# A change to a kernel

A Trainium2 kernel in raw Bass. Each change is traced through the code before it is run; then its result is given, and at the end why.

## The inputs

From the reference program:

~~~python
D_MODEL = 2048
BATCH = 1
SEQ = 256
DEPTH = 1
GRID_W = 64
CTX_LEN = 256
EPS = 1e-6
N_BRANCH = 3
N_MOD = 6
N_HEADS = 16
N_KV_HEADS = 4
HEAD_DIM = 128
GROUP = N_HEADS // N_KV_HEADS
ROPE_PAIRS = HEAD_DIM // 4
ROPE_THETA = 10000.0
Q_BLOCK = 128
Q_WIDTH = N_HEADS * HEAD_DIM
KV_WIDTH = N_KV_HEADS * HEAD_DIM
LRU_WIDTH = D_MODEL
LRU_BLOCKS = 16
LRU_BLOCK = LRU_WIDTH // LRU_BLOCKS
LRU_CONV = 4
LRU_C = 8.0
SC_WIDTH = D_MODEL
SC_CONV = 3
PEER_HEADS = 8
PEER_NKEYS = 128
PEER_EXPERTS = PEER_NKEYS * PEER_NKEYS
PEER_QDIM = 256
PEER_TOPK = 16
PEER_BLOCK = 64
IN_SPLITS = (Q_WIDTH, KV_WIDTH, KV_WIDTH, LRU_WIDTH, LRU_WIDTH, SC_WIDTH, SC_WIDTH, SC_WIDTH, N_BRANCH * D_MODEL)
IN_WIDTH = Q_WIDTH + 2 * KV_WIDTH + 2 * LRU_WIDTH + 3 * SC_WIDTH + N_BRANCH * D_MODEL
kernel_name = 'hybrid_dit_gqa_rglru_shortconv_peer'
~~~

The reference program's inputs, by name, type and shape:

~~~text
x: float32 [1, 256, 2048]
c: float32 [1, 2048]
ctx: float32 [1, 256, 2048]
c_ctx: float32 [2048]
w_mod: float32 [1, 2048, 12288]
b_mod: float32 [1, 12288]
norm_mix: float32 [1, 2048]
norm_ffn: float32 [1, 2048]
w_in: float32 [1, 2048, 19456]
q_norm: float32 [1, 128]
k_norm: float32 [1, 128]
lru_conv_w: float32 [1, 4, 2048]
lru_conv_b: float32 [1, 2048]
lru_wa: float32 [1, 2, 16, 128, 128]
lru_ba: float32 [1, 2, 2048]
lru_wx: float32 [1, 2, 16, 128, 128]
lru_bx: float32 [1, 2, 2048]
lru_lambda: float32 [1, 2, 2048]
sc_conv_w: float32 [1, 3, 2048]
sc_conv_b: float32 [1, 2048]
w_o_attn: float32 [1, 2048, 2048]
w_o_lru: float32 [1, 2048, 2048]
w_o_sc: float32 [1, 2048, 2048]
w_out: float32 [1, 2048, 2048]
peer_wq: float32 [1, 2048, 2048]
peer_k1: float32 [1, 8, 128, 128]
peer_k2: float32 [1, 8, 128, 128]
peer_u: float32 [1, 16384, 2048]
peer_v: float32 [1, 16384, 2048]
~~~

## The kernel

This version passes the check below. Parts that the changes do not touch are left out, as marked.

~~~python
import numpy as np
import concourse.bass as bass
from concourse import mybir
from contextlib import ExitStack
F32 = mybir.dt.float32
F32R = mybir.dt.float32r
U32 = mybir.dt.uint32
ALU = mybir.AluOpType
ACT = mybir.ActivationFunctionType
AX = mybir.AxisListType
P = 128
D = 2048
KT = D // P
T = 256
CW = 256
HK = KT // 2
NCH = D // CW
HEADS, KVH, HD = 16, 4, 128
GRID_W = 64
ROPE_PAIRS = HD // 4
EPS = 1e-6
LRU_TAPS, SC_TAPS = 4, 3
PH, NKEYS, TOPK = 8, 128, 16
EXPERTS = NKEYS * NKEYS
RING = 4
PIECE = HK // 2
SPLITS = 4
AHEAD = 5
TINY = 1e-30
LOW = -3.0e38
GELU_A, GELU_S = 0.044715, 2.0 * (2.0 / np.pi) ** 0.5
SCALE = float(HD) ** -0.5
MOD_H = 2 * 2 * NCH
LRU0 = MOD_H
OUT0 = LRU0 + 4 * NCH
KV0 = OUT0 + 4 * NCH
Q0 = KV0 + 8
OUT1 = Q0 + 2 * NCH
SC0 = OUT1 + 4 * NCH
OUT2 = SC0 + 6 * NCH
WO0 = OUT2 + 4 * NCH
WQ0 = WO0 + 2 * NCH
HALVES = WQ0 + 2 * PH
MT = 4 * D // P
PCOLS, _at = {}, 0
for _name, _n in (("c", 2 * KT), ("b_mod", 2 * KT), ("norm_mix", KT), ("q_norm", 1), ("k_norm", 1),
                  ("lru_w", LRU_TAPS * KT), ("lru_b", KT), ("ba", 2 * KT), ("bx", 2 * KT), ("lam", 2 * KT),
                  ("sc_w", SC_TAPS * KT), ("sc_b", KT)):
    PCOLS[_name] = (_at, _n)
    _at += _n
PW = _at
CC = {"ident": (0, P), "rot": (P, P), "cos": (2 * P, T), "sin": (2 * P + T, T), "iota": (2 * P + 2 * T, TOPK)}
CCW = 2 * P + 2 * T + TOPK
class Steps:
    def __init__(self, sem, names, primed=False):
        self.sem, self.names, self.ahead, self.next = sem, list(names), len(names) if primed else 0, 0
        assert len(set(self.names)) == len(self.names)
    def inc(self, name):
        assert self.names[self.next % len(self.names)] == name, (name, self.names[self.next % len(self.names)])
        self.next += 1
        return self.sem, 1
    def at(self, i, name):
        return self.sem, i * len(self.names) + (self.ahead + self.names.index(name) + 1)
ARENA = 212800
def build(nc, a_stream, a_params, a_consts, a_x, a_ctx, a_gates, a_crow, a_wmod, a_bmod, a_gffn, a_keys, a_u, a_v, out):
    ctx = ExitStack()
    with ctx:
        m_dram = nc.dram_tensor("m_rows", [4, D], F32, kind="Internal").ap()
        m_flat = m_dram.rearrange("r (c n) -> (r c) n", n=P)
        x2_dram = nc.dram_tensor("x2_rows", [2, P, D], F32, kind="Internal").ap()
        def sem(name):
            return ctx.enter_context(nc.semaphore(name))
        OFF = -(-nc.sbuf_base // 32) * 32
        ctx.enter_context(nc.sbuf_tensor("arena", [P, ARENA // 4 + 8], F32))
        def sb(name, offset, shape, dt=F32):
            size = int(np.prod(shape[1:])) * 4
            assert offset % 32 == 0 and offset + size <= ARENA, (name, offset, size)
            return nc.alloc_sbuf_tensor_at(name, shape, dt, offset=OFF + offset)
        HB = HK * CW * 4
        W = [sb(f"w{s}", s * HB, [P, HK, CW]) for s in range(RING)]
        R_SPLIT = RING * HB
# ... lines 82 to 92 stand in the diff
        y = sb("y", R_Y, [P, KT, T])
        R_E = 180224
        R_C = 204800
        par = sb("par", R_C, [P, PW])
        con = sb("con", R_C + 1312, [P, CCW])
        R_D = R_C + 1312 + CCW * 4
        ones = sb("ones", R_D, [P, P])
        sT = sb("sT", R_D + 512, [P, KT, 2])
        mcol = sb("mcol", R_D + 640, [P, 2 * KT, 2])
        cof = sb("cof", R_D + 896, [P, 2, 2 * KT])
        tiny = sb("tiny", R_D + 1152, [P, 2])
        def pc(name, i=0, n=1):
            return par[:, PCOLS[name][0] + i:PCOLS[name][0] + i + n]
        ident = con[:, 0:P]
        rotm = con[:, P:2 * P]
        cosT = con[:, 2 * P:2 * P + T]
        sinT = con[:, 2 * P + T:2 * P + 2 * T]
        iota = con[:, 2 * P + 2 * T:CCW]
        xs = sb("xs", R_BR, [P, 4, D])
        xT = sb("xT", R_Y, [P, KT, 4 * P])
        junk = sb("junk", R_SPLIT, [P, D])
        ssq = sb("ssq", R_SPLIT + 8192, [P, 4])
        rin0 = sb("rin0", R_SPLIT + 8224, [P, 4])
        sig0 = sb("sig0", R_SPLIT + 8256, [P, 2 * KT])
        mrow = sb("mrow", R_SPLIT + 16384, [P, 2 * D])
        lm = [sb(f"lm{i}", R_SPLIT + 8448 + 128 * i, [P, 2 * KT]) for i in range(6)]
        o = R_Y
        wg = sb("wg", o, [P, 2, 4, P]); o += 4096
        pad = sb("pad", o, [P, 2, 2, T + LRU_TAPS - 1]); o += 4160
        ub = sb("ub", o, [P, 2, 2 * T]); o += 4096
        tt_ = sb("tt", o, [P, 2, 2 * T]); o += 4096
        aa = sb("aa", o, [P, 2, 2 * T]); o += 4096
        sq = sb("sq", o, [P, 2, 2 * T]); o += 4096
        iu = sb("iu", o, [P, 2, 2 * T]); o += 4096
        hf = sb("hf", o, [P, 2 * T]); o += 2048
        hb = sb("hb", o, [P, 2 * T]); o += 2048
        gp = sb("gp", o, [P, 2 * T]); o += 2048
        gl = sb("gl", o, [P, 2 * T]); o += 2048
        hs = sb("hs", o, [P, T]); o += 1024
        sg0 = sb("sg0", R_C - 2048, [P, 2 * T])
        assert o <= R_C - 2048
        sg = sb("sg", R_E, [P, 2 * T])
        zt = sb("zt", R_E + 2048, [P, 2 * T])
        mr = [sb(f"mr{i}", R_E + 4096 + i * 8192, [P, D]) for i in range(2)]
        srow = sb("srow", R_HC + 16384, [P, D])
        ssig = sb("ssig", R_HC + 24576, [P, D])
        brow = sb("brow", R_D + 1216, [P, P])
        mrows = sb("mrows", R_D + 1728, [P, P])
        mcols = sb("mcols", R_D + 2240, [P, MT])
        kT = sb("kT", R_E, [P, KVH, 2 * T])
        vT = sb("vT", R_E + 8192, [P, 4, KVH * HD])
        o = R_HC
        kS = sb("kS", o, [P, 2 * T]); o += 2048
        vS = sb("vS", o, [P, 4, HD]); o += 2048
        nsq = sb("nsq", o, [P, 2 * T]); o += 2048
        nri = sb("nri", o, [P, 2 * T]); o += 2048
        qn = sb("qn", o, [P, 2 * T]); o += 2048
        rt1 = sb("rt1", o, [P, 2 * T]); o += 2048
        rt2 = sb("rt2", o, [P, 2 * T]); o += 2048
        qr = sb("qr", o, [P, 2, 2 * T]); o += 4096
# ... lines 153 to 159 stand in the diff
        cb = sb("cb", R_HC + 6176, [P, 2 * T])
# ... lines 161 to 179 stand in the diff
        rep = sb("rep", o, [P, 2 * NKEYS]); o += 1024
        cand = sb("cand", o, [P, TOPK, TOPK]); o += 1024
        crep = sb("crep", o, [P, TOPK, TOPK]); o += 1024
        oh = sb("oh", o, [P, TOPK, TOPK]); o += 1024
        dg = sb("dg", o, [P, 4, P]); o += 2048
        tv = sb("tv", o, [P, 2, TOPK]); o += 128
        ti = sb("ti", o, [P, 2, TOPK], U32); o += 128
        tif = sb("tif", o, [P, 2, TOPK]); o += 128
        ts_ = sb("ts_", o, [P, TOPK]); o += 64
        tp = sb("tp", o, [P, TOPK], U32); o += 64
        tph = sb("tph", o, [P, 2, TOPK], U32); o += 128
        tpf = sb("tpf", o, [P, 2, TOPK]); o += 128
        te = sb("te", o, [P, 2, TOPK]); o += 128
        tn = sb("tn", o, [P, 8]); o += 32
        idx = sb("idx", o, [P, 2, 2, TOPK], U32); o += 256
        gate = sb("gate", o, [P, 2, TOPK]); o += 128
        dot = sb("dot", o, [P, 2, TOPK]); o += 128
        gw = sb("gw", o, [P, TOPK]); o += 64
        gs = sb("gs", o, [P, TOPK]); o += 64
        wt = sb("wt", o, [P, 2, TOPK]); o += 128
        assert o <= R_C, o
        fst = sb("fst", R_D + 1184, [P, 8])
        junk2 = sb("junk2", R_BR + 16384, [P, D])
        ps = ctx.enter_context(nc.psum_tensor("ps", [P, 8, 2 * T], F32))
        arrived = [sem(f"arrived{s}") for s in range(RING)]
        piece_used = sem("piece_used")
        hi_done, lo_done = sem("hi_done"), sem("lo_done")
        apart_count = [sem("apart_dve"), sem("apart_pool")]
        par_in, xs_in = sem("par_in"), sem("xs_in")
        wg_in, x2_in, m_in = sem("wg_in"), sem("x2_in"), sem("m_in")
        mr_in = [sem("mr_in0"), sem("mr_in1")]
        crow_in, brow_in, m_stored = sem("crow_in"), sem("brow_in"), sem("m_stored")
        rows_in = sem("rows_in")
        keys_in, x2_stored, last_in, stored = sem("keys_in"), sem("x2_stored"), sem("last_in"), sem("stored")
        u_in = [sem(f"u_in{i}") for i in range(NU)]
        v_in = [sem(f"v_in{i}") for i in range(NV)]
        A0 = Steps(sem("act_start"), ["sig", "ez"] + [f"ss{i}" for i in range(4)] + ["rt"])
        V0_ = Steps(sem("dve_start"), ["ones", "tiny", "eps", "st", "neg", "abs", "z2", "rz", "s", "s2", "q0"]
                    + [f"q{i}" for i in range(1, 8)] + ["s1", "mx", "sp", "c4", "c8", "rin"] + [f"xn{i}" for i in range(4)]
                    + [f"xT{k}" for k in range(KT)])
        PM = Steps(sem("pe_mod"), ["rows"])
        AH = Steps(sem("act_h"), [f"{w}{k}" for k in range(KT) for w in ("c", "x")])
        P0 = Steps(sem("pe_start"), [f"xT{k}" for k in range(KT)])
        VM = Steps(sem("dve_mod"), ["m0", "m1"], primed=True)
        LAG = 2
        VH = Steps(sem("dve_h"), ["col", "b", "sc"] + [w for k in range(KT + LAG) for w in
                   [f"{w}{k}" for w in "cx" if k < KT] + [f"lo_{w}{k - LAG}" for w in "cx" if k >= LAG]])
        PL = Steps(sem("pe_lru"), [f"g{b}{d}{w}" for b in (0, 1) for d in (0, 1) for w in "ri"], primed=True)
        AD = Steps(sem("act_pad"), ["pad0", "pad1"], primed=True)
        AL = Steps(sem("act_lru"), ["gq"] + [w for b in (0, 1) for w in
                   [f"{w}{b}" for w in ("r0_", "i0_", "r1_", "i1_", "t0_", "t1_", "e0_", "e1_", "sq")] + ([] if b else ["gs"])], primed=True)
        VT = Steps(sem("dve_taps"), [f"tap{b}{k}" for b in (0, 1) for k in range(4)], primed=True)
        VL = Steps(sem("dve_lru"), [w for b in (0, 1) for w in [f"{w}{b}" for w in ("iu", "rc", "n1", "n2")] + ([] if b else ["gp", "gx"])
                   + [f"{w}{b}" for w in ("a", "dq", "dr", "sf", "sc", "sx", "hs")] + ([] if b else ["gl"])
                   + [f"{w}{b}" for w in ("ly", "bh", "bl")]], primed=True)
        VZ = Steps(sem("dve_pad"), ["lru", "sc"])
        AO = [Steps(sem(f"act_out{b}"), ["sg"], primed=True) for b in range(3)]
        VO = [Steps(sem(f"dve_out{b}"), ["z"] + ["ya"] * (b > 0) + ["yh", "yl"] * (b == 2), primed=True) for b in range(3)]
        VC = Steps(sem("dve_products"), ["p0", "p1"], primed=True)
        AC = Steps(sem("act_silu"), ["sig"])
        VY = Steps(sem("dve_silu"), ["s"])
        PT = Steps(sem("pe_mrows"), ["t"])
        VB = Steps(sem("dve_mrows"), ["b"])
        VK = Steps(sem("dve_kv"), ["v0", "v1", "v2", "v3"] + [f"{w}{h}" for h in range(KVH)
                   for w in ("rc", "kn", "kc", "t1", "t2", "kr")])
        AK = Steps(sem("act_kv"), [f"{w}{h}" for h in range(KVH) for w in ("sq", "rt")])
        PK = Steps(sem("pe_kv"), [f"{w}{h}" for h in range(KVH) for w in ("ss", "rot")])
        SB = (4, 5, 2)
        units = [(c, hh, qt) for c in (0, 1) for hh in (0, 1) for qt in (0, 1)]
        def of_half(name, units_, c):
            return [f"{name}{c}{hh}{qt}" for hh, qt in (divmod(n, 2) for n in units_)]
        PN = Steps(sem("pe_qnorm"), ["ss", "rot"], primed=True)
        AN = Steps(sem("act_qnorm"), ["sq", "rt"], primed=True)
        VN = Steps(sem("dve_qnorm"), ["rc", "qn", "t1", "t2", "qr"], primed=True)
        PQ = Steps(sem("pe_q"), [w for c in (0, 1) for w in
                   of_half("s", (0, 1, 2), c) + of_half("t", (0,), c) + of_half("s", (3,), c) + of_half("t", (1,), c) + [f"o{c}0"]
                   + of_half("t", (2, 3), c) + [f"o{c}1"]], primed=True)
        AQ = Steps(sem("act_q"), [w for c in (0, 1) for w in
                   of_half("ex", (0, 1, 2), c) + of_half("pt", (0,), c) + of_half("ex", (3,), c) + of_half("pt", (1, 2, 3), c)], primed=True)
        two_steps = lambda a, b, n, c: of_half(a, (n,), c) + of_half(b, (n,), c)
        VQ = Steps(sem("dve_q"), [w for c in (0, 1) for w in
                   two_steps("mx", "nm", 0, c) + two_steps("mx", "nm", 1, c) + two_steps("rs", "pn", 0, c)
                   + two_steps("mx", "nm", 2, c) + two_steps("rs", "pn", 1, c) + two_steps("mx", "nm", 3, c)
                   + two_steps("rs", "pn", 2, c) + [f"av{c}0", f"al{c}0"] + two_steps("rs", "pn", 3, c) + [f"av{c}1", f"al{c}1"]],
                   primed=True)
        staged = sem("staged")
        AS = Steps(sem("act_sc"), ["cg0", "cg1"], primed=True)
        VS = Steps(sem("dve_sc"), [w for i in (0, 1) for w in [f"cu{i}"] + [f"k{k}{b}_{i}" for k in range(SC_TAPS) for b in (0, 1)] + [f"{w}{i}" for w in ("bg", "bh", "bl")]], primed=True)
        VW = Steps(sem("dve_wout"), [f"{w}{c}{t}" for c in (0, 1) for t in (0, 1) for w in ("m", "a")], primed=True)
        VF = Steps(sem("dve_ffn"), ["g1", "rc0"] + [f"{w}{t}{half}" for half in (0, 1) for t in (0, 1) for w in ("hm", "ha")] + ["acc0"])
        AF = Steps(sem("act_ffn"), ["ss0", "ss1", "rt"] + [f"hT{k}" for k in range(KT)])
        PF = Steps(sem("pe_ffn"), [f"hT{k}" for k in range(KT)])
        PR = Steps(sem("pe_route"), ["s0", "s1"])
        AR = Steps(sem("act_queries"), ["q"])
        AX_ = Steps(sem("act_gates"), ["ex0", "ex1"])
        top = [f"{w}{s}" for s in (0, 1) for w in ("ma", "ia", "mr", "mb", "ib")]
        VR = Steps(sem("dve_route"), [w + f"_{t}" for t in (0, 1) for w in top + ["cand", "ma2", "ia2", "mr2", "mb2", "ib2",
                   "fi", "nm", "hi", "lo", "fp", "o1", "p1", "e1", "o2", "p2", "e2", "idx", "rg", "gt"]])
        AG = Steps(sem("act_gelu"), ["sg0", "sg1"])
        AE = Steps(sem("act_experts"), [f"dg{t}{k}" for t in (0, 1) for k in range(TOPK)], primed=True)
        VE = Steps(sem("dve_experts"), [w for t in (0, 1) for w in [f"d{t}{k}" for k in range(TOPK)]
                   + [f"{w}{t}" for w in ("g1", "g2", "g3", "g4", "w")]], primed=True)
        VA = Steps(sem("dve_adds"), ["ac0", "ac1"], primed=True)
        PE_ = Steps(sem("pe_experts"), [f"v{t}{k}" for t in (0, 1) for k in range(TOPK)], primed=True)
        VX = Steps(sem("dve_last"), ["m0", "o0", "m1", "o1"])
        PRIMED_V = [VM, VT, VL, VC] + VO + [VN, VQ, VS, VW, VE, VA]
        PRIMED_A = [AD, AL] + AO + [AN, AQ, AS, AE]
        PRIMED_P = [PL, PN, PQ, PE_]
        block = ctx.enter_context(nc.Block())
        def apart(engine):
            engine.sem_inc(apart_count[engine is nc.gpsimd], 1)
        @block.sync
        def _(sp):
            for s in range(RING):
                sp.dma_start(W[s][:, :, :], a_stream[s].rearrange("p (k n) -> p k n", n=CW)).then_inc(arrived[s], 16)
            def load(i, s):
                sp.dma_start(W[s][:, :, :], a_stream[bass.ds(i * RING + s, 1), :, :].rearrange("o p (k n) -> (o p) k n", n=CW))\
                    .then_inc(arrived[s], 16)
            def by_pe(i0, i1):
                with sp.Fori(i0, i1) as i:
                    for s in range(RING):
                        sp.wait_ge(piece_used, i * (2 * RING) + 2 * (s - RING + 1))
                        load(i, s)
            by_pe(1, LRU0 // RING + 1)
            with sp.Fori(LRU0 // RING + 1, WQ0 // RING + 1) as i:
                for s in range(RING):
                    sp.wait_ge(lo_done, i * (2 * RING) + 2 * (s - RING + 1 - LRU0))
                    load(i, s)
            by_pe(WQ0 // RING + 1, HALVES // RING)
            for t in (0, 1):
                sp.wait_ge(*VX.at(0, f"o{t}"))
                sp.dma_start(out[t], acc[:, t, :]).then_inc(stored, 16)
            sp.wait_ge(stored, 32)
        @block.tensor
        def _(pe):
            for st_ in PRIMED_P:
                pe.sem_inc(st_.sem, st_.ahead)
            mm = nc.tensor.matmul
            def pieces(first, turn, per, p0, n):
                for p in range(p0, p0 + n):
                    pe.wait_ge(lo_done, turn * per + 2 * (first - LRU0) + p + 1)
                    yield (p - p0) * PIECE, wh[p % SPLITS], wl[p % SPLITS]
            def proj(first, turn, p0, outs, moving, per=8, part=range(4)):
                for p in part:
                    (k0, hi, lo), = pieces(first, turn, per, p0 + p, 1)
                    for kk in range(PIECE):
                        k = p * PIECE + kk
                        started = set()
                        for blk in (0, 1):
                            cols = slice(blk * P, (blk + 1) * P)
                            for w, parts in ((hi, (0, 1)), (lo, (0,))):
                                for i, src in enumerate(moving):
                                    bank, c0 = outs(blk, i)
                                    for part_ in parts:
                                        last = mm(ps[:, bank, c0:c0 + T], w[:, kk, cols], src[part_][:, k, :],
# ... lines 335 to 340 stand in the diff
                    for kk in range(PIECE):
                        k = p * PIECE + kk
                        for t, (src, tile) in enumerate(still):
                            out_, first_in_bank = outs(t)
                            cols = slice(tile * P, (tile + 1) * P)
                            mm(out_, src[0][:, k, cols], hi[:, kk, :], start=(k == 0 and first_in_bank), stop=False, skip_group_check=True)
                            mm(out_, src[0][:, k, cols], lo[:, kk, :], start=False, stop=False, skip_group_check=True)
                            last = mm(out_, src[1][:, k, cols], hi[:, kk, :], start=False, stop=(k == KT - 1), skip_group_check=True)
                    last.then_inc(piece_used, 1)
            def mod_turns(i0, i1):
                with pe.Fori(i0, i1) as i:
                    for c in (0, 1):
                        pe.wait_ge(*VM.at(i - 1, f"m{c}"))
                        for q in (0, 1):
                            s = 2 * c + q
                            pe.wait_ge(arrived[s], i * 16 + 16)
                            for kk in range(HK):
                                k = q * HK + kk
                                last = mm(ps[0:2, c, 0:CW], sT[:, k, :], W[s][:, kk, :], start=(k == 0), stop=(k == KT - 1))
                            last.then_inc(piece_used, 2)
            pe.wait_ge(*V0_.at(0, "st"))
            mod_turns(0, MOD_H // 8)
            pe.wait_ge(par_in, 32)
            for k in range(KT):
                if k == 0:
                    pe.wait_ge(*V0_.at(0, "xn3"))
                if k >= 4:
                    pe.wait_ge(*V0_.at(0, f"xT{k - 4}"))
                for t in range(4):
                    last = nc.tensor.transpose(ps[:, 4 + k % 4, t * P:(t + 1) * P], xs[:, t, k * P:(k + 1) * P], ident)
                last.then_inc(*P0.inc(f"xT{k}"))
            mod_turns(MOD_H // 8, MOD_H // 4)
            pe.wait_ge(*VM.at(MOD_H // 4 - 1, "m1"))
            for i in range(2 * KT):
                last = nc.tensor.transpose(ps[:, 2, 2 * i:2 * i + 2], mrow[0:2, i * P:(i + 1) * P], ident[0:2, 0:2])
# ... lines 376 to 382 stand in the diff
                    pe.wait_ge(*(AL.at(j, "e1_0") if b else AL.at(j - 1, "e1_1")))
                    pe.wait_ge(*(VL.at(j, "iu0") if b else VL.at(j - 1, "iu1")))
                    for d in (0, 1):
                        for w in (0, 1):
                            mm(ps[:, 3 + 2 * w + d, :], wg[:, b, 2 * d + w, :], ub[:, b, :], start=True, stop=True)\
                                .then_inc(*PL.inc(f"g{b}{d}{'ri'[w]}"))
                pe.wait_ge(*VL.at(j - 1, "gl"))
                proj(LRU0, j, 4, lambda blk, i: (2, blk * T), (hx,))
                pe.wait_ge(wg_in, j * 16 + 16)
# ... lines 392 to 398 stand in the diff
            lru_turn(NCH - 1, False)
            def out_section(n, h0):
                with pe.Fori(0, NCH) as j:
                    pe.wait_ge(*AO[n].at(j - 1, "sg"))
                    proj(h0, j, 0, lambda blk, i: (0, blk * T), (hx,))
                    if n == 0:
                        pe.wait_ge(*VL.at(NCH - 1, "bl1"))
                        pe.wait_ge(*VO[n].at(j - 1, "z"))
                    elif n == 1:
                        pe.wait_ge(*VQ.at(KVH - 1, "al11"))
                        pe.wait_ge(*VO[n].at(j - 1, "z"))
                    else:
                        pe.wait_ge(*VS.at(NCH // 2 - 1, "bl1"))
                        pe.wait_ge(*VO[n].at(j - 1, "z"))
                    proj(h0, j, 4, lambda blk, i: (1, blk * T), (br,))
# ... lines 414 to 420 stand in the diff
            def q_piece(turn, p):
                proj(Q0, turn, p // 4 * 4, lambda blk, i: (p // 4 % 2, blk * T), (hx,), part=(p % 4,))
            def k_ss(h):
                pe.wait_ge(*AK.at(0, f"sq{h}"))
                pe.wait_ge(*VK.at(0, "v3"))
                mm(ps[:, 4 + 2 * (h % 2), :], ones[:, :], nsq[:, :], start=True, stop=True).then_inc(*PK.inc(f"ss{h}"))
            def k_rot(h):
                pe.wait_ge(*VK.at(0, f"kn{h}"))
                mm(ps[:, 5 + 2 * (h % 2), 0:T], rotm, qn[:, T:2 * T], start=True, stop=True).then_inc(*PK.inc(f"rot{h}"))
            def q_ss(u):
                pe.wait_ge(*AN.at(u, "sq"))
                pe.wait_ge(*VN.at(u - 1, "t2"))
                mm(ps[:, 3, :], ones[:, :], nsq[:, :], start=True, stop=True).then_inc(*PN.inc("ss"))
            def q_rot(u):
                pe.wait_ge(*VN.at(u, "qn"))
                mm(ps[:, 3, :], rotm, qn[:, :], start=True, stop=True).then_inc(*PN.inc("rot"))
            k_ss(0)
            k_rot(0)
            q_piece(0, 0)
            k_ss(1)
            q_piece(0, 1)
            q_piece(0, 2)
            k_rot(1)
            k_ss(2)
            q_piece(0, 3)
            q_piece(0, 4)
            k_rot(2)
            k_ss(3)
            q_piece(0, 5)
            q_piece(0, 6)
            k_rot(3)
            q_ss(0)
            q_piece(0, 7)
            q_rot(0)
            def attention_turn(g, more):
                for c in (0, 1):
                    project, norm = more, more or c == 0
                    def score(m):
                        n = 4 * c + m
                        _, hh, qt = units[n]
                        if n >= 3:
                            pe.wait_ge(*AQ.at(g, "ex%d%d%d" % units[n - 3]))
                        mm(ps[:, SB[n % 3], :], qr[:, c, hh * T + qt * P:hh * T + (qt + 1) * P], kS[:, :], start=True, stop=True)\
                            .then_inc(*PQ.inc(f"s{c}{hh}{qt}"))
                    def turned(m):
                        n = 4 * c + m
                        _, hh, qt = units[n]
                        pe.wait_ge(*VQ.at(g, f"pn{c}{hh}{qt}"))
                        pe.wait_ge(*(AQ.at(g, "pt%d%d%d" % units[n - 1]) if n else AQ.at(g - 1, "pt111")))
                        for kt in range(4):
                            last = nc.tensor.transpose(ps[:, 6, kt * P:(kt + 1) * P], pr[:, n % 3, kt * P:(kt + 1) * P], ident)
                        last.then_inc(*PQ.inc(f"t{c}{hh}{qt}"))
                    def weighted(hh):
                        pe.wait_ge(*AQ.at(g, f"pt{c}{hh}1"))
                        pe.wait_ge(staged, 2 * g + 2)
                        pe.wait_ge(*(VQ.at(g, "al%d%d" % divmod(2 * c + hh - 1, 2)) if c or hh else VQ.at(g - 1, "al11")))
                        for kt in range(4):
                            last = mm(ps[:, 7, 0:T], vS[:, kt, :], pT[:, hh, kt, :], start=(kt == 0), stop=(kt == 3))
                        last.then_inc(*PQ.inc(f"o{c}{hh}"))
                    pe.wait_ge(*VN.at(g * 2 + c, "qr"))
                    pe.wait_ge(staged, 2 * g + 1)
                    score(0)
                    score(1)
                    if project:
                        q_piece(g, 8 + 4 * c)
                    if norm:
                        q_ss(g * 2 + (c + 1))
                    score(2)
                    turned(0)
                    if project:
                        q_piece(g, 9 + 4 * c)
                    score(3)
                    turned(1)
                    weighted(0)
                    if project:
                        q_piece(g, 10 + 4 * c)
                    if norm:
# ... lines 498 to 510 left out
            with pe.Fori(0, NCH // 2) as i:
                for w in (0, 1):
                    pe.wait_ge(*VS.at(i - 1, f"bg{w}"))
                    for c in range(3):
                        proj(SC0, i, 12 * w + 4 * c, lambda blk, _: (3 * w + c, blk * T), (hx,), per=24)
# ... lines 516 to 524 left out
            for k in range(KT):
# ... lines 526 to 529 left out
                for t in (0, 1):
                    last = nc.tensor.transpose(ps[:, 4 + k % 4, t * P:(t + 1) * P], hN[:, t, k * P:(k + 1) * P], ident)
                last.then_inc(*PF.inc(f"hT{k}"))
            pe.wait_ge(*AF.at(0, f"hT{KT - 1}"))
            def route(turn, slot0):
                for q in (0, 1):
                    s = slot0 + q
                    pe.wait_ge(arrived[s], turn * 16 + 16 * (WQ0 // RING + 1))
                    for kk in range(HK):
                        k = q * HK + kk
                        for blk in (0, 1):
                            last = mm(ps[:, 4, blk * T:(blk + 1) * T], W[s][:, kk, blk * P:(blk + 1) * P], hT[:, k, :],
                                      start=(k == 0 and blk == 0), stop=(k == KT - 1), skip_group_check=True)
                    last.then_inc(piece_used, 2)
            def scores(h, first=False):
                pe.wait_ge(*AR.at(h, "q"))
                if not first:
                    pe.wait_ge(*VR.at(h - 1, "ib1_1"))
                pe.wait_ge(keys_in, h * 16 + 16)
                for t in (0, 1):
                    for s in (0, 1):
                        last = mm(ps[:, 5 + t, s * NKEYS:(s + 1) * NKEYS], qT[:, s, t * P:(t + 1) * P], keys[:, s, :],
                                  start=(s == 0), stop=True, skip_group_check=True)
                    last.then_inc(*PR.inc(f"s{t}"))
            def experts(h, *tiles):
                for t in tiles:
                    for k in range(TOPK):
# ... lines 557 to 561 left out
                        for b in range(4):
                            last = mm(ps[:, b, :], dg[:, k % 4, :], V[n % NV][:, b * 512:(b + 1) * 512],
                                      start=(k == 0), stop=(k == TOPK - 1))
                        last.then_inc(*PE_.inc(f"v{t}{k}"))
# ... lines 566 to 578 left out
        def _(act):
# ... lines 580 to 597 left out
            fn(rin0[:, :], ssq[:, :], ACT.Sqrt, scale=1.0 / D, bias=tiny[:, 1:2]).then_inc(*A0.inc("rt"))
            def split(first, turn, per, p, slots=None):
                s, q = (p // 2) % RING, p % 2
                act.wait_ge(arrived[s], turn * (per * 2) + 16 * ((first + p // 2) // RING + 1))
                act.wait_ge(piece_used, turn * per + (2 * first + p - SPLITS + 1))
                fn(wh[p % SPLITS][:, :, :], W[s][:, q * PIECE:(q + 1) * PIECE, :], ACT.Copy).then_inc(hi_done, 1)
            for k in range(KT):
                for w, to, at in (("c", hc, 0), ("x", hx, T)):
                    act.wait_ge(*VH.at(0, f"{w}{k}"))
                    if k % PIECE == 0 and w == "c":
                        split(LRU0, 0, 0, k // PIECE)
# ... lines 609 to 611 left out
            split(LRU0, 0, 0, AHEAD - 1)
            split(LRU0, 0, 0, 5)
            split(LRU0, 0, 0, 6)
            def pads(j, used):
                act.wait_ge(piece_used, used)
# ... lines 617 to 620 left out
            pads(0, 2 * LRU0 + 4)
            split(LRU0, 0, 0, 7)
            def lru_turn(j, more):
                def gate_work(b):
                    for d in (0, 1):
                        for w, name in enumerate(("ba", "bx")):
# ... lines 627 to 639 left out
                for p in (8, 9, 10):
                    split(LRU0, j, 8, p)
                act.wait_ge(piece_used, j * 8 + (2 * LRU0 + 8))
                act.wait_ge(*VL.at(j - 1, "gl"))
                fn(gp[:, :], ps[:, 2, :], ACT.Square).then_inc(*AL.inc("gq"))
                split(LRU0, j, 8, 11)
# ... lines 646 to 648 left out
                if more:
                    for p in (12, 13, 14):
                        split(LRU0, j, 8, p)
                    pads(j + 1, j * 8 + (2 * LRU0 + 12))
                    split(LRU0, j, 8, 15)
# ... lines 654 to 658 left out
                else:
                    split(LRU0, j, 8, 12)
# ... lines 661 to 663 left out
            def out_section(n, h0):
                with act.Fori(0, NCH) as j:
                    for p in (5, 6, 7):
                        split(h0, j, 8, p)
                    act.wait_ge(piece_used, j * 8 + (2 * h0 + 4))
# ... lines 669 to 673 left out
            for p in range(5, 20):
                split(KV0, 0, 0, p)
            act.wait_ge(piece_used, 2 * Q0)
# ... lines 677 to 685 left out
            def q_square(u, c, used):
                act.wait_ge(piece_used, used)
# ... lines 688 to 767 left out
            act.dma_start(srow[:, :], a_crow.to_broadcast([P, D])).then_inc(crow_in, 16)
# ... lines 769 to 773 left out
            with act.Fori(0, NCH // 2) as i:
                for w in (0, 1):
                    for p in (5, 6, 7):
                        split(SC0, i, 24, 12 * w + p)
                    act.wait_ge(piece_used, i * 24 + (2 * SC0 + 12 * w + 4))
# ... lines 779 to 785 left out
            act.wait_ge(piece_used, 2 * WO0)
# ... lines 787 to 789 left out
            for i, r in enumerate((m2r, m3r, m4r)):
                act.dma_start(r[:, :], m_dram[i:i + 1, :].to_broadcast([P, D])).then_inc(rows_in, 16)
            act.dma_start(gfr[:, :], a_gffn.to_broadcast([P, D])).then_inc(rows_in, 16)
# ... lines 793 to 805 left out
            fn(fst[:, 2:4], fst[:, 0:2], ACT.Sqrt, scale=1.0 / D, bias=tiny[:, 1:2]).then_inc(*AF.inc("rt"))
# ... lines 807 to 811 left out
            act.dma_start(m5r[:, :], m_dram[3:4, :].to_broadcast([P, D])).then_inc(last_in, 16)
            def queries(h, first=False):
                act.wait_ge(piece_used, h * 4 + (2 * WQ0 + 4))
                if not first:
# ... lines 816 to 832 left out
            def turn(h, more=True, queries_too=True):
# ... lines 834 to 837 left out
                if not more:
                    act.wait_ge(*VE.at(h, "g31"))
                    act.wait_ge(x2_stored, 32)
                    act.dma_start(x2b[:, :, :], x2_dram.rearrange("t p d -> p t d")).then_inc(last_in, 16)
# ... lines 842 to 849 left out
            with act.Fori(0, PH - 2) as h:
                turn(h)
            turn(PH - 2, queries_too=False)
            turn(PH - 1, more=False, queries_too=False)
        @block.vector
        def _(dve):
# ... lines 856 to 863 left out
            def low(first, turn, per, p):
                s, q = (p // 2) % RING, p % 2
                dve.wait_ge(hi_done, turn * per + (2 * (first - LRU0) + p + 1))
                tt(wl[p % SPLITS][:, :, :], W[s][:, q * PIECE:(q + 1) * PIECE, :], wh[p % SPLITS][:, :, :].bitcast(F32), ALU.subtract)\
                    .then_inc(lo_done, 1)
            def mod_rows(i0, i1):
                with dve.Fori(i0, i1) as i:
                    for c in (0, 1):
                        dve.wait_ge(piece_used, i * 8 + (4 * c + 4))
# ... lines 873 to 917 left out
            for k in range(KT + LAG):
# ... lines 919 to 922 left out
                if k >= LAG:
                    i = k - LAG
                    for w, to, at in (("c", hc, 0), ("x", hx, T)):
                        dve.wait_ge(*AH.at(0, f"{w}{i}"))
                        tt(to[1][:, i, :], xT[:, i, at:at + T], to[0][:, i, :].bitcast(F32), ALU.subtract).then_inc(*VH.inc(f"lo_{w}{i}"))
                if k < KT and k % PIECE == PIECE - 1:
                    low(LRU0, 0, 0, k // PIECE)
# ... lines 930 to 987 left out
            def lru_turn(j, more):
                low(LRU0, j, 8, 11)
# ... lines 990 to 993 left out
                if more:
                    low(LRU0, j, 8, 12)
                scans(j, 0)
                if more:
                    low(LRU0, j, 8, 13)
                lru_out(j, 0)
                if more:
                    low(LRU0, j, 8, 14)
                    taps(j + 1, 0)
                    low(LRU0, j, 8, 15)
# ... lines 1004 to 1007 left out
                if more:
                    low(LRU0, j, 8, 16)
                drives(j, 1)
                if more:
                    low(LRU0, j, 8, 17)
                scans(j, 1)
                low(LRU0, j, 8, 18 if more else 12)
                lru_out(j, 1)
            low(LRU0, 0, 0, 4)
            low(LRU0, 0, 0, 5)
            low(LRU0, 0, 0, 6)
            taps(0, 0)
            low(LRU0, 0, 0, 7)
            taps(0, 1)
            low(LRU0, 0, 0, 8)
            low(LRU0, 0, 0, 9)
            low(LRU0, 0, 0, 10)
# ... lines 1025 to 1031 left out
            def out_section(n, h0):
                with dve.Fori(0, NCH) as j:
# ... lines 1034 to 1039 left out
                    dve.wait_ge(piece_used, j * 8 + (2 * h0 + 8))
# ... lines 1041 to 1058 left out
            for p in range(5, 20):
                low(KV0, 0, 0, p)
            dve.wait_ge(piece_used, 2 * Q0)
# ... lines 1062 to 1155 left out
            with dve.Fori(0, NCH // 2) as i:
                for w in (0, 1):
# ... lines 1158 to 1162 left out
                    dve.wait_ge(piece_used, i * 24 + (2 * SC0 + 12 * w + 8))
# ... lines 1164 to 1167 left out
                    for k in range(SC_TAPS):
                        if k:
                            dve.wait_ge(*VS.at(i, f"k{k - 1}1_{w}"))
                        for b in (0, 1):
                            wk = par[:, bass.ds(i * 4 + (PCOLS["sc_w"][0] + k * KT + 2 * w + b), 1)]
                            if k == 0:
                                tsc(cv[:, b, :], cu[:, b, 0:T], wk, par[:, bass.ds(i * 4 + (PCOLS["sc_b"][0] + 2 * w + b), 1)],
                                    ALU.mult, ALU.add).then_inc(*VS.inc(f"k0{b}_{w}"))
# ... lines 1176 to 1179 left out
                    dve.wait_ge(piece_used, i * 24 + (2 * SC0 + 12 * w + 12))
# ... lines 1181 to 1196 left out
            def out_rows(i, more):
                for c in (0, 1):
                    for p in (range(5, 8), range(8, 12))[c] if more or c == 0 else ():
                        low(WO0, i, 8, p)
                    dve.wait_ge(piece_used, i * 8 + (2 * WO0 + 4 * c + 4))
# ... lines 1202 to 1216 left out
            for half in (0, 1):
                cols_ = slice(half * D // 2, (half + 1) * D // 2)
                for t in (0, 1):
                    stt(hN[:, t, cols_], x2[:, t, cols_], fst[:, 4 + t:5 + t], gfr[:, cols_], ALU.mult, ALU.mult).then_inc(*VF.inc(f"hm{t}{half}"))
                    dve.wait_ge(*VF.at(0, f"hm{t}{half}"))
                    tt(hN[:, t, cols_], hN[:, t, cols_], m3r[:, cols_], ALU.add).then_inc(*VF.inc(f"ha{t}{half}"))
            nc.vector.memset(acc[:, :, :], 0.0).then_inc(*VF.inc("acc0"))
            dve.wait_ge(*VF.at(0, "acc0"))
            def route(h, t, odd, used=True):
# ... lines 1226 to 1241 left out
                for s in (0, 1):
                    part = slice(s * NKEYS, (s + 1) * NKEYS)
                    first8(ps[:, 5 + t, part], rep[:, part], tv[:, s, :], ti[:, s, :], f"ma{s}", f"ia{s}", f"mr{s}")
                    yield
                    next8(rep[:, part], tv[:, s, :], ti[:, s, :], f"mr{s}", f"mb{s}", f"ib{s}")
# ... lines 1247 to 1261 left out
                tsc(tph[:, 0, :], tp[:, :], 4, None, ALU.logical_shift_right).then_inc(*VR.inc(n("hi")))
                tsc(tph[:, 1, :], tp[:, :], TOPK - 1, None, ALU.bitwise_and).then_inc(*VR.inc(n("lo")))
                dve.wait_ge(*VR.at(h, n("lo")))
# ... lines 1265 to 1284 left out
            def dots(h, t, routed=(), added=None):
                routed = iter(routed)
                for k in range(TOPK):
                    n = t * TOPK + k
                    dve.wait_ge(u_in[n % NU], h * (2 * TOPK // NU * 16) + 16 * (n // NU + 1))
                    stt(U[n % NU][:, :], U[n % NU][:, :], 1.0, hN[:, t, :], ALU.mult, ALU.mult, accum_out=dot[:, t, k:k + 1])\
# ... lines 1291 to 1306 left out
            def add(h, t):
                dve.wait_ge(*PE_.at(h, f"v{t}{TOPK - 1}"))
                tt(acc[:, t, :], acc[:, t, :], ps[:, 0:4, :].rearrange("p b n -> p (b n)"), ALU.add).then_inc(*VA.inc(f"ac{t}"))
            def turn(h, odd, used=True):
                dots(h, 1, route(h + 1, 0, 1 - odd, used), (h - 1, 1))
                dots(h + 1, 0, route(h + 1, 1, 1 - odd, used), (h, 0))
            def final(t):
                dve.wait_ge(*VA.at(PH - 1, f"ac{t}"))
                dve.wait_ge(last_in, 32)
                tt(acc[:, t, :], acc[:, t, :], m5r[:, :], ALU.mult).then_inc(*VX.inc(f"m{t}"))
                dve.wait_ge(*VX.at(0, f"m{t}"))
                tt(acc[:, t, :], acc[:, t, :], x2b[:, t, :], ALU.add).then_inc(*VX.inc(f"o{t}"))
# ... lines 1319 to 1325 left out
            with dve.Fori(0, PH // 2 - 1) as i:
                turn(i * 2 + 1, 1)
                turn(i * 2 + 2, 0)
# ... lines 1329 to 1334 left out
        def _(pool):
# ... lines 1336 to 1340 left out
            def rows_u(h, odd, t, k):
# ... lines 1342 to 1344 left out
                pool.wait_ge(*(VE.at(h, "d%d%d" % divmod(n - NU, TOPK)) if n >= NU else VE.at(h - 1, f"d1{TOPK - NU + k}")))
                apart(pool)
                nc.gpsimd.indirect_dma_start(out=U[n % NU][:, :], out_offset=None, in_=a_u,
                                             in_offset=bass.IndirectOffsetOnAxis(ap=idx[:, odd, t, k:k + 1], axis=0)).then_inc(u_in[n % NU], 16)
# ... lines 1349 to 1354 left out
            def turn(h, odd, more=True, begun=0):
# ... lines 1356 to 1364 left out
            for k in range(TOPK):
                rows_u(0, 0, 0, k)
                if k == NU - 1:
# ... lines 1368 to 1370 left out
            turn(0, 0, begun=4)
            with pool.Fori(0, PH // 2 - 1) as i:
                turn(i * 2 + 1, 1)
                turn(i * 2 + 2, 0)
            turn(PH - 1, 1, more=False)
def kernel(**inputs):
# ... lines 1377 to 1379 left out
    def cols(v):
# ... lines 1381 to 1386 left out
    q, k, v, lx, lg, bg, cg, u, g0, g1, g2 = (int(x) // CW * 2 for x in np.cumsum(
        [0, D, KVH * HD, KVH * HD] + [D] * 7))
# ... lines 1389 to 1396 left out
    assert len(stream) == HALVES
    cc = np.stack([cols(a["c"])[:, :], cols(a["c_ctx"])], axis=2).reshape(P, 2 * KT)
    params = np.concatenate([
        cc, cols(a["b_mod"][0, :2 * D]), cols(a["norm_mix"]), a["q_norm"].reshape(P, 1), a["k_norm"].reshape(P, 1),
        cols(a["lru_conv_w"][0]), cols(a["lru_conv_b"]), cols(a["lru_ba"][0]), cols(a["lru_bx"][0]), cols(a["lru_lambda"][0]),
        cols(a["sc_conv_w"][0]), cols(a["sc_conv_b"])], axis=1)
# ... lines 1403 to 1416 left out
    arrays = {
        "stream": stream, "params": params, "consts": consts, "x": a["x"][0], "ctx": a["ctx"][0], "gates": gates,
        "crow": a["c"],
        "wmod": a["w_mod"][0, :, 2 * D:].T.reshape(MT, P, D), "bmod": a["b_mod"][0, 2 * D:].reshape(MT, P), "gffn": a["norm_ffn"], "keys": keys,
# ... lines 1421 to 1427 left out
    args.append(nc.dram_tensor("out", (2, P, D), F32, kind="ExternalOutput").ap())
    build(nc, *args)
    r = run(nc, [{f"in_{k}": v for k, v in arrays.items()}], core_ids=[0])
    return r.results[0]["out"].reshape(1, 2 * P, D)
~~~

## The check

Each version is built for the chip and then run in the instruction-level simulator with its race detector on. The run must end, and the outputs must be finite and agree with the reference within bounds. A version can fail by a data race, a semaphore race, a deadlock, NaN or inf, wrong values, a read of memory that it has not written, or a refusal by the build. The simulator fills memory that was never written with NaN and refuses most reads of bytes that still belong to an earlier tile.

## Change 1, to the kernel above

~~~diff
--- before.py
+++ after.py
@@ -82,11 +82,12 @@
         PB = PIECE * CW * 4
         wh = [sb(f"wh{i}", R_SPLIT + i * PB, [P, PIECE, CW], F32R) for i in range(SPLITS)]
         wl = [sb(f"wl{i}", R_SPLIT + (SPLITS + i) * PB, [P, PIECE, CW], F32R) for i in range(SPLITS)]
-        R_HX = 65536
+        R_HX = 98304
         pair = lambda name, at: [sb(name + w, at + i * KT * T * 4, [P, KT, T], F32R) for i, w in enumerate(("_hi", "_lo"))]
         hx = pair("hx", R_HX)
-        R_HC = 98304
+        R_HC = 65536
         hc = pair("hc", R_HC)
+        both = sb("both", R_HC, [P, 2, 2, KT, T], F32R)
         R_BR = 131072
         br = pair("br", R_BR)
         R_Y = 163840
@@ -153,7 +154,7 @@
         pr = sb("pr", o, [P, 3, 2 * T]); o += 6144
         pT = sb("pT", o, [P, 2, 4, T]); o += 8192
         st = sb("st", R_D + 3264, [P, 8, 4])
-        assert o <= R_BR
+        assert o <= R_HC + 32768
         cg = sb("cg", R_HC, [P, 2 * T])
         cu = sb("cu", R_HC + 2048, [P, 2, T + SC_TAPS - 1])
         cv = sb("cv", R_HC + 4128, [P, 2, T])
@@ -161,19 +162,19 @@
         yf = pair("y", R_HC)
         x2 = sb("x2", R_HX, [P, 2, D])
         xm = sb("xm", R_E, [P, CW])
-        hN = sb("hN", R_HX + 16384, [P, 2, D])
+        hN = sb("hN", R_HC + 16384, [P, 2, D])
         hT = sb("hT", R_HC, [P, KT, T])
         NU, NV = 4, 8
-        U = [sb(f"u{i}", R_HC + 16384 + 8192 * i, [P, D]) for i in range(NU)]
+        U = [sb(f"u{i}", R_HX + 16384 + 8192 * i, [P, D]) for i in range(NU)]
         V = [sb(f"v{i}", at, [P, D]) for i, at in enumerate(
             [R_SPLIT + 8192 * i for i in range(4)] + [R_HX, R_HX + 8192, R_Y + 8192, R_Y + 16384])]
-        acc = sb("acc", R_HC + 16384 + 8192 * NU, [P, 2, D])
+        acc = sb("acc", R_HX + 16384 + 8192 * NU, [P, 2, D])
         m2r = sb("m2r", R_Y, [P, D])
         m3r = sb("m3r", R_Y + 8192, [P, D])
         m4r = sb("m4r", R_BR, [P, D])
         gfr = sb("gfr", R_BR + 8192, [P, D])
         m5r = sb("m5r", R_Y, [P, D])
-        x2b = sb("x2b", R_HC + 16384, [P, 2, D])
+        x2b = sb("x2b", R_HX + 16384, [P, 2, D])
         o = R_Y + 24576
         keys = sb("keys", o, [P, 2, NKEYS]); o += 1024
         qT = sb("qT", o, [P, 2, T]); o += 2048
@@ -335,6 +336,17 @@
                                                   start=(k == 0 and bank not in started), stop=(k == KT - 1), skip_group_check=True)
                                         started.add(bank)
                     last.then_inc(piece_used, 1)
+            def proj_both(first, turn, p0, banks, per=8, part=range(4)):
+                for p in part:
+                    (k0, hi, lo), = pieces(first, turn, per, p0 + p, 1)
+                    for kk in range(PIECE):
+                        k = p * PIECE + kk
+                        for blk in (0, 1):
+                            cols = slice(blk * P, (blk + 1) * P)
+                            for n, (w, part_) in enumerate(((hi, 0), (hi, 1), (lo, 0))):
+                                last = mm(ps[:, banks + blk, :].rearrange("p (s t) -> p s t", s=2), w[:, kk, cols], both[:, :, part_, k, :],
+                                          start=(k == 0 and n == 0), stop=(k == KT - 1 and n == 2), skip_group_check=True)
+                    last.then_inc(piece_used, 1)
             def tokens(first, turn, per, p0, outs, still):
                 for p in range(4):
                     (k0, hi, lo), = pieces(first, turn, per, p0 + p, 1)
@@ -376,7 +388,7 @@
             last.then_inc(*PM.inc("rows"))
             for p in range(4):
                 pe.wait_ge(*VH.at(0, f"lo_x{(p + 1) * PIECE - 1}"))
-                proj(LRU0, 0, 0, lambda blk, i: (blk, i * T), (hc, hx), part=(p,))
+                proj_both(LRU0, 0, 0, 0, part=(p,))
             def lru_turn(j, more):
                 def gate_products(b):
                     pe.wait_ge(*VT.at(j, f"tap{b}3"))
@@ -392,7 +404,7 @@
                 gate_products(0)
                 if more:
                     pe.wait_ge(*AD.at(j, "pad1"))
-                    proj(LRU0, j, 8, lambda blk, i: (blk, i * T), (hc, hx))
+                    proj_both(LRU0, j, 8, 0)
                 gate_products(1)
             with pe.Fori(0, NCH - 1) as j:
                 lru_turn(j, True)
@@ -414,7 +426,7 @@
             out_section(0, OUT0)
             pe.wait_ge(*VO[0].at(NCH - 1, "z"))
             for c in (0, 1):
-                proj(KV0, 0, 4 * c, lambda blk, i: (2 * c + blk, i * T), (hc, hx))
+                proj_both(KV0, 0, 4 * c, 2 * c)
             for c in (0, 1):
                 tokens(KV0, 0, 0, 8 + 4 * c, lambda t: (ps[:, 4 + 2 * c + t // 2, (t % 2) * CW:(t % 2 + 1) * CW], t % 2 == 0),
                        [(hc, 0), (hc, 1), (hx, 0), (hx, 1)])
~~~

### Trace

1. The diff, hunk by hunk.
- (a) `R_HX` goes from 65536 to 98304 and `R_HC` from 98304 to 65536. `both` `[P, 2, 2, KT, T]` F32R is added at `R_HC`.
- (b) The assert after `pT` is rebased to `R_HC + 32768`.
- (c) `hN` is rebased to `R_HC + 16384`. `U`, `acc` and `x2b` are rebased on `R_HX`.
- (d) `proj_both` is added: PE, banks `banks + blk`, semaphores `lo_done` and `piece_used`.
- (e) The first LRU products, banks 0 and 1.
- (f) The LRU products of turn j+1.
- (g) The KV projections, banks 0 to 3.
`x2`, `hT`, `V[4]`, `V[5]`, `yf`, `cg`, `srow`, `kS` and their neighbours move implicitly with their bases.

2. Addresses. HB = 8·256·4 = 8192, so `R_SPLIT` = 32768. PB = 4096, and eight split buffers end at 65536. One half of a pair takes 16·256·4 = 16384 bytes. `hc_hi` is 65536..81920, `hc_lo` 81920..98304, `hx_hi` 98304..114688, `hx_lo` 114688..131072. `both` has 2·2·16·256·4 = 65536 bytes and covers 65536..131072. Its strides per partition are s = 8192 elements (32768 bytes), part = 4096 elements (16384 bytes), k = 256 elements. Thus `both[:, 0, part]` is `hc[part]` and `both[:, 1, part]` is `hx[part]`, byte for byte.

3. Space under the assert. From `R_HC`: kS 2048, vS 2048, nsq, nri, qn, rt1, rt2 10240, qr 4096, pr 6144, pT 8192. The sum is 32768, exactly `R_HC + 32768`. Without the rebase it would have been a weaker bound. `pT` ends at 98304, just below `hx`, which the Q pieces still read during attention. There is no overlap.

4. Late buffers, absolute. `hN` was 65536+16384 = 81920 and is 65536+16384 = 81920. `U` was 98304+16384 = 114688 and stays there, ending at 147456. `acc` stays 147456..163840, `x2b` stays 114688..131072. What really moves: `x2` with `V[4]`, `V[5]` from 65536 to 98304, `hT` from 98304 to 65536, and `yf` from 98304..131072 to 65536..98304.

5. `yf_lo` is now 81920..98304, which is `hN`; formerly these were apart. Can `hN` be written while PE still reads `yf`? The first write is `stt(hN[:, t, cols_], x2[:, t, cols_], fst[:, 4 + t:5 + t], ...)`. It needs `fst`, derived from the sums of squares of all of `x2`. The output rows feeding `x2` wait `piece_used, i * 8 + (2 * WO0 + 4 * c + 4)` on this same DVE queue. For the last turn i = 3, c = 1 that is 2·WO0+32, all 32 pieces of the `WO0` section; the increment sits on the last matmul of a piece, and the Trainium skill's page "TensorE: Matmul & The Clock Gate" states that matmuls complete in program order. So every `yf` read is done before `hN` is touched.

6. `x2` against `hx`: both sit at `R_HX` before and after, so any load of `x2` meets the same last reader. The last `hx` reader is section OUT2's first four pieces per turn, before 2·`WO0`. `x2` against `yf`: 98304..114688 against 65536..98304, disjoint as needed while rows are formed. The exact load of `x2` is in lines left out.

7. `hT` at 65536..81920 lies over `yf_hi`. PE's `PF` transposes read `hN` at 81920 and up, so ACT's copies into `hT` do not overlap their source. `hT` is read by `route` while `U` loads write 114688 and up and `V[4]`, `V[5]` write 98304..114688. No overlap with `hT`. `V[4]`, `V[5]` cover `x2` as before, hence the same relation to its store and reads. `hN` is read by `dots` to the end; `V[5]` ends at 114688 and the split buffers at 65536, neither reaches it.

8. `x2b` load at 114688..131072 overlaps `U[0]`, `U[1]`, with `act.wait_ge(*VE.at(h, "g31"))` before it. Address and wait are unchanged. `m4r`, `gfr` at 131072..147456 against `U[2]`, `U[3]`, and `junk2` against `acc`: all absolute addresses as they were.

9. `srow`, `ssig` at `R_HC`+16384..32768 are 81920..98304 now. `cg`, `cu`, `cv`, `cb` end at 65536+8224. All stay inside the old `hc`, relative order among `R_HC` users unchanged, and `hx` stays clear. `xs` 131072..163840 and `xT` 163840..196608 do not touch either pair, so writing `hc`/`hx` from `xT` is safe; `mrow` ends at 65536, just where `hc` begins.

10. `proj_both`, operand shapes. Stationary `w[:, kk, cols]` is [128,128]. Moving `both[:, :, part_, k, :]` is [128,2,256], 512 columns, the stated maximum. The partition dimension is dim 0; the later step 8192 stays in the named tensor's row of 16384 elements (largest start 4096+3840, plus 8192+255 = 16383). Output `ps[:, banks + blk, :]` split as (s t) is [128,2,256], contiguous, 512 fp32 = one bank. The PSUM page of the Trainium skill allows exactly that. The dtype is F32R on both sides, as before.

11. Who writes `both`? Nobody under that name. The bytes are written through `hc[i]`, `hx[i]`, both F32R at the same offsets: hi by ACT (`AH`), lo by DVE (`to[1][:, i, :]`). Content and initialisation hold by address. Does a builder check want an F32R operand's producer under the same tensor name? The Trainium skill does not say, and no printed line has such a check; this stays a remaining uncertainty, not a finding.

12. Ordering of the first read. For p = 0 PE waits `lo_x3`. DVE order is lo_c3, then lo_x3, and before lo_x3 DVE waited AH `x3`, whose predecessor is `c3`. All of k = 0..3 of four halves are complete. Middle p = 2 waits `lo_x11`, k = 8..11; last p = 3 waits `lo_x15`. The merged matmul reads hc and hx together and needs no more than that.

13. Accumulation. p = 0, kk = 0: blk 0, n = 0 starts bank 0 over all 512 columns; n = 1 (hi·lo part) and n = 2 (lo·hi part) add. blk 1 starts bank 1. Formerly the start was issued for column half 0 and half 1 relied on cleared bits; now one write covers both. Middle p = 2, kk = 1: k = 9, no start. Last p = 3, kk = 3: k = 15, n = 2 stops. One start per bank per group, the three products per k unchanged.

14. Arguments. (e) `proj_both(LRU0, 0, 0, 0, part=(p,))`: p0 = 0, banks = 0. (f) p0 = 8, banks 0 with turn j; wait is `j*8 + 8 + p + 1`, as `proj` had with per = 8. (g) p0 = 4c, banks 2c, 2c+1; turn 0. Column order hc then hx equals the old `i * T` with `(hc, hx)`, so readers of the banks see the same layout.

15. Counts. `last.then_inc(piece_used, 1)` once per piece, on blk 1's third matmul, the last in issue order. The number of pieces is the same, so SP, ACT and DVE thresholds stay met. The waits preceding each call (`AD.at(j, "pad1")`, `VO[0] z`) are kept, and banks 0 to 3 are covered as before.

16. Weighing. The layout swap is consistent with absolute addresses preserved for most late buffers, and the merged product equals the old ones. The riskiest new overlap is `hN` on `yf_lo`, closed by `piece_used, i * 8 + (2 * WO0 + 4 * c + 4)`; the riskiest new read is `both`, closed by `VH` `lo_x`. What could still refuse it is an unseen producer check on the alias. The forecast is a pass.

Verdict before the run: it passes the check (chance of passing: 83 in 100).

### Result

The version read memory that it had not written, or went out of bounds.

~~~text
RuntimeError: Attempt to read data for sbuf tensor both_65 (id: 23) accessed memory that's potentially conflicting with
  - hx_hi_61 (line 78, 
~~~

## Trying a fix

The message refuses a read through `both` because its bytes may belong to `hx_hi`, allocated at its line 78. The text is cut there, so further owners are not shown. The change set this off with `both = sb("both", R_HC, ...)`, a separate tensor over 65536..131072. ACT and DVE write those bytes through `hc` and `hx`; `proj_both` then reads `both[:, :, part_, k, :]`, under which nothing was ever written. At s = 1, part 0, the read falls in 98304..114688, exactly `hx_hi`. Step 11 raised the doubt but trusted the address. The repair must give writers and readers one tensor. Making `hc` and `hx` slices of `both` does this at one place and keeps the merged matmul. All three `proj_both` calls are covered; `br` and `yf` have no second reading name.

~~~diff
--- before.py
+++ after.py
@@ -85,8 +85,8 @@
         R_HX = 98304
         pair = lambda name, at: [sb(name + w, at + i * KT * T * 4, [P, KT, T], F32R) for i, w in enumerate(("_hi", "_lo"))]
-        hx = pair("hx", R_HX)
         R_HC = 65536
-        hc = pair("hc", R_HC)
         both = sb("both", R_HC, [P, 2, 2, KT, T], F32R)
+        hc = [both[:, 0, i, :, :] for i in range(2)]
+        hx = [both[:, 1, i, :, :] for i in range(2)]
         R_BR = 131072
         br = pair("br", R_BR)
~~~

Each slice is `[P, KT, T]` at its old address, so every printed index still fits and writes now belong to `both`. No byte or count changes. New risks are a left-out line that needs a tensor rather than a slice, and ownership or race tracking by whole tensor: `kS` and its neighbours overwrite the `hc` half while `hx` is still read. Tracking by bytes allows that, which makes a pass likely. Chance of passing: 83 in 100.

The patched version passed the check.

The pass confirms that `both`, `hc` and `hx` as one tensor satisfy the check, and that the later `kS` writes into the `hc` half leave the `hx` reads accepted. By the code, addresses, instructions and waits are unchanged, so the patch only quiets the check, by meeting its ownership rule. It gives up no part of the change or overlap; no other printed place needs mending. The patched version was not run on a chip. ScalarE's writes of the hi halves stand in lines left out, so that they now go through the slices of `both` is inferred from the names and from the pass.

## Why change 1 failed

The deciding rule stands in the check's text: the simulator refuses most reads of bytes that still belong to an earlier tile. Before the change, `proj` read each half through the same `hc` or `hx` tensor that ScalarE and VectorE had written, so writer and reader always shared a tensor.

On a chip only addresses count: all four halves sit at identical offsets with the same dtype, and `VH.at(0, f"lo_x{(p + 1) * PIECE - 1}")` orders the first read after the writes. By the code, only the checker objects to this read; a chip run is not run.

The trace in hindsight. Step 11 reached the right place and let it go. It wrote "Nobody under that name", then asked whether a producer check exists and left it as "a remaining uncertainty, not a finding". The check section had already answered with its rule on bytes of an earlier tile. Equal addresses were assumed to carry ownership along.

Step 9 says that `srow`, `ssig`, `cg` and their neighbours stay inside the old `hc`. That is false, though it did not cause the failure: they now lie in 65536..98304, which is the new `hc` and was the old `hx`.

Step 16 then named `VH` `lo_x` as the line closing the read of `both`. That wait settles time order only, as step 12 showed; it does not make `both` the owner. Step 6 of the address work and the shape work in step 10 hold, and the sums in steps 2 and 3 recount correctly. The overlap of `hN` and `yf_lo` weighed in step 5 was not what the message reports, and it remains in the patched version, which passed.

To carry over. When a change adds a second tensor allocated over bytes that other tensors fill, check that every byte read through the new tensor was last written through it; matching addresses and a correct wait do not satisfy a checker that tracks ownership, while views sliced from one tensor do.
